# A change to a kernel

A Trainium2 kernel in raw Bass. Each change is traced through the code before it is run; then its result is given, and at the end why.

## The inputs

From the reference program:

~~~python
D_MODEL = 1024
BATCH = 1
SEQ = 2048
DEPTH = 1
CHUNK = 64
PLE_DIM = 256
CONV_DIM = 512
CONV_WIDTH = 31
N_HEADS = 8
N_KV_HEADS = 2
HEAD_DIM = 64
ATTN_DIM = N_HEADS * HEAD_DIM
KV_DIM = N_KV_HEADS * HEAD_DIM
GROUP = N_HEADS // N_KV_HEADS
WINDOW = 128
WINDOW_CHUNKS = WINDOW // CHUNK
ROPE_THETA = 10000.0
D_FF = 2816
FFN_CONV_WIDTH = 3
N_BRANCHES = 2
EPS = 1e-6
IN_DIM = 2 * CONV_DIM + ATTN_DIM + 2 * KV_DIM + N_BRANCHES * D_MODEL
kernel_name = "hybrid_conformer_swa_sink_gated_block"
_drawn_inputs = setup_inputs
def setup_inputs(seed: int = 0) -> dict:
    key = jax.random.key(seed)
    ks = jax.random.split(key, 24)
    L, D = DEPTH, D_MODEL
    gain = lambda k, n: 1.0 + _normal(k, (L, n), 0.05)
    return {
        "x": _normal(ks[0], (BATCH, SEQ, D), 1.0),
        "p": _normal(ks[1], (DEPTH, BATCH, SEQ, PLE_DIM), 1.0),
        "positions": (jnp.arange(SEQ, dtype=jnp.int32)[None, :]
                      + jax.random.randint(ks[2], (BATCH, 1), 0, 1024, dtype=jnp.int32)),
        "g_pre_mix": gain(ks[3], D),
        "w_in": _normal(ks[4], (L, D, IN_DIM), D ** -0.5),
        "conv_dw_w": _normal(ks[5], (L, CONV_WIDTH, CONV_DIM), CONV_WIDTH ** -0.5),
        "conv_dw_b": _normal(ks[6], (L, CONV_DIM), 0.02),
        "conv_ln_g": gain(ks[7], CONV_DIM),
        "conv_ln_b": _normal(ks[8], (L, CONV_DIM), 0.02),
        "w_conv_out": _normal(ks[9], (L, CONV_DIM, D), CONV_DIM ** -0.5),
        "attn_sinks": _normal(ks[10], (L, N_HEADS), 1.0),
        "w_attn_out": _normal(ks[11], (L, ATTN_DIM, D), ATTN_DIM ** -0.5),
        "w_out": _normal(ks[12], (L, D, D), D ** -0.5),
        "g_post_mix": gain(ks[13], D),
        "g_pre_ffn": gain(ks[14], D),
        "w_up": _normal(ks[15], (L, D, 2 * D_FF), D ** -0.5),
        "ffn_dw_w": _normal(ks[16], (L, FFN_CONV_WIDTH, D_FF), FFN_CONV_WIDTH ** -0.5),
        "ffn_dw_b": _normal(ks[17], (L, D_FF), 0.02),
        "w_down": _normal(ks[18], (L, D_FF, D), D_FF ** -0.5),
        "g_post_ffn": gain(ks[19], D),
        "w_ple": _normal(ks[20], (L, PLE_DIM, D), PLE_DIM ** -0.5),
        "w_ple_gate": _normal(ks[21], (L, D, D), D ** -0.5),
    }
def setup_inputs(seed=0):
    import zlib
    import numpy as np
    out = dict(_drawn_inputs(seed))
    spreads = {}
    factors = {'conv_ln_b': 3.695, 'attn_sinks': 8.0, 'ffn_dw_b': 5.066}
    for name, (base, spread) in spreads.items():
        noise = np.random.default_rng([zlib.crc32(name.encode()), seed]).standard_normal(out[name].shape)
        drawn = base * np.exp(spread * noise) if base else spread * noise
        out[name] = __import__('jax').numpy.asarray(drawn.astype(out[name].dtype))
    for name, factor in factors.items():
        out[name] = (out[name] * factor).astype(out[name].dtype)
    return out
~~~

## The kernel

This version passes the check below. Parts that the changes do not touch are left out, as marked.

~~~python
from contextlib import ExitStack
import numpy as np
import concourse.bass as bass
from concourse import mybir
F32 = mybir.dt.float32
F32R = mybir.dt.float32r
I32 = mybir.dt.int32
ALU = mybir.AluOpType
ACT = mybir.ActivationFunctionType
AX = mybir.AxisListType
ds = bass.ds
P = 128
D = 1024
# ... lines 14 to 17 left out
KD_ = D // P
# ... lines 19 to 24 left out
PAIRS = HEADS // 2
CH = 64
# ... lines 27 to 29 left out
FB = (0, 8, 16, NF)
FN = 8
PLE = 256
NP = PLE // P
EPS = 1e-6
SCALE = HD ** -0.5
SLOTS = 3
B_GLU = 0
# ... lines 38 to 56 left out
EARLY = 1
EARLY_TILES = 4
# ... lines 59 to 79 left out
ORDER = block_order()
PLACE = {cb: n for n, cb in enumerate(ORDER)}
# ... lines 82 to 86 left out
for _n, (_c, _b) in enumerate(ORDER):
# ... lines 88 to 91 left out
    _loads[_n % SLOTS] += 16 if _fresh else 32
    _stores[_n % SLOTS] += 32 if _fresh else 0
    LOADED.append(_loads[_n % SLOTS])
    STORED.append(_stores[_n % SLOTS])
assert len(ORDER) == NB * CHUNKS and _count == NB
def ple_first_tile(c):
    return EARLY_TILES if c == EARLY else 0
def ple_count(c, j):
    return sum(KD_ - ple_first_tile(i) for i in range(c)) + j + 1 - ple_first_tile(c)
COLS = {}
def _col(name, n):
# ... lines 103 to 109 stand in the diff
def norm_order():
    order = [(X, 0), (LN, 0)]
    for c in range(CHUNKS):
        if c + 1 < CHUNKS:
            order.append((X, c + 1))
# ... lines 115 to 125 left out
LAST_DIRECT = (POST, CHUNKS - 1), (PF, CHUNKS - 1)
# ... lines 127 to 132 left out
TWO_PI = 2 * np.pi
C1 = 6.28125
C2 = float(np.floor((TWO_PI - C1) * 2 ** 20) / 2 ** 20)
C3 = float(np.float32(TWO_PI - C1 - C2))
MAGIC = 1.5 * 2 ** 23
PI_IN = 3.1415925
def build_kernel(nc, x, p, positions, weights, columns, identity, split_weights, ple_early, out):
    with ExitStack() as ctx:
# ... lines 141 to 146 left out
        def sb(name, shape, dt, at=None):
            n = 4 * int(np.prod(shape[1:]))
            return nc.alloc_sbuf_tensor_at(name, shape, dt, offset=region(n) if at is None else at)
        K = 1024
        w_hi = sb("w_hi", [P, SLOTS, 8, P], F32R)
        at = region(SLOTS * 4 * K)
        w_lo = sb("w_lo", [P, SLOTS, 8, P], F32R, at)
        w_stage = sb("w_stage", [P, SLOTS, 8, P], F32, at)
        u_hi = sb("u_hi", [P, KD_, T], F32R)
        u_lo = sb("u_lo", [P, KD_, T], F32R)
        at = region(32 * K)
        ca_hi = sb("ca_hi", [P, KD_, T], F32R, at)
        ca_lo = sb("ca_lo", [P, KD_, T], F32R, at + 16 * K)
        f_hi = sb("f_hi", [P, FN, T], F32R, at)
        f_lo = sb("f_lo", [P, FN, T], F32R, at + 16 * K)
        ple_first = sb("ple_first", [P, 6, T], F32, at + 16 * K)
        ple_rest = sb("ple_rest", [P, 2, T], F32, at + 8 * K)
        at = region(32 * K)
# ... lines 165 to 167 left out
        at = region(16 * K)
        gate_a = sb("gate_a", [P, KD_, T], F32, at)
        acc = sb("acc", [P, KD_, T], F32, at)
        at = region(4 * (NC * (HALO + T) + NC * T))
# ... lines 172 to 182 left out
        at = region(2 * K)
        v_feat = sb("v_feat", [P, T], F32, at)
        r_last = sb("r_last", [P, T], F32, at)
        at = region(8 * K)
# ... lines 187 to 191 left out
        at = region(4 * K)
        sin_t = sb("sin_t", [P, T], F32, at)
        cos_t = sb("cos_t", [P, T], F32, at + 2 * K)
        trig = sb("trig", [P, 2, T], F32, at)
        at = region(4 * K)
# ... lines 197 to 201 left out
        at = region(4 * K)
# ... lines 203 to 206 left out
        at = region(6 * K)
        angle = sb("angle", [P, T], F32, at)
        turns = sb("turns", [P, T], F32, at + 2 * K)
        pos_i = sb("pos_i", [P, T], I32, at + 4 * K)
        at = region(4 * K)
# ... lines 212 to 214 left out
        p_feat = sb("p_feat", [P, NP, T], F32, at)
        u_tmp = sb("u_tmp", [P, 2, T], F32, at)
        at = region(2 * K)
# ... lines 218 to 221 left out
        r_row = sb("r_row", [P, T], F32)
        ident = sb("ident", [P, P], F32)
        ones = sb("ones", [P, P], F32)
# ... lines 225 to 230 stand in the diff
        s_m = sb("s_m", [P, 2 * PAIRS], F32, at + 32 * 1)
        s_neg = sb("s_neg", [P, 2 * PAIRS], F32, at + 32 * 2)
        s_sink = sb("s_sink", [P, 2 * PAIRS], F32, at + 32 * 3)
# ... lines 234 to 236 left out
        ps = ctx.enter_context(nc.psum_tensor("ps", [P, 8, T], F32))
        BC = 7
        GLU_BANK = (1, 3), (0, 2), (1, 3), (4, 5)
        XS = 5
        EARLY_BANK = 1, 0, 2, XS
# ... lines 242 to 254 left out
        def column(name, i=0):
            first, n = COLS[name]
            return col[:, first + i:first + i + 1]
        def column_range(name):
            first, n = COLS[name]
            return col[:, first:first + n]
        def ffn_weight(k):
            return column_range("ffn_w").rearrange("p (t k) -> p t k", k=3)[:, :, k]
        def four(ap):
            return ap.rearrange("p (t n) -> p t n", t=TT)
        def sum_bank(kind, c):
# ... lines 266 to 271 stand in the diff
            q = t // 8
            return B_UP[q] + 2 * (t - FB[q])
        def up_bank(t):
# ... lines 275 to 289 left out
        ident_loaded = sem("ident_loaded")
        const_loaded, xh_loaded, pos_loaded, p_loaded, out_stored = map(
            sem, ("const_loaded", "xh_loaded", "pos_loaded", "p_loaded", "out_stored"))
        x_loaded = [sem(f"x_loaded_{t}") for t in range(TT)]
        w_loaded = [sem(f"w_loaded_{i}") for i in range(SLOTS)]
        w_stored = [sem(f"w_stored_{i}") for i in range(SLOTS)]
        setup = sem("setup")
        block_done = sem("block_done")
        w_hi_ready = sem("w_hi_ready")
        w_lo_ready = sem("w_lo_ready")
        u_scaled, u_hi_ready, u_lo_ready = map(sem, ("u_scaled", "u_hi_ready", "u_lo_ready"))
        row_root, row_square, row_step, bc_ready, s_hi_ready, s_lo_ready = map(
            sem, ("row_root", "row_square", "row_step", "bc_ready", "s_hi_ready", "s_lo_ready"))
        sq_ready, ss_added, ss_zeroed, ssum_done = map(sem, ("sq_ready", "ss_added", "ss_zeroed", "ssum_done"))
        trig_step, trig_ready, trig_done = map(sem, ("trig_step", "trig_ready", "trig_done"))
        glu_sig, glu_done, halo_in, halo_out, conv_tap = map(sem, ("glu_sig", "glu_done", "halo_in", "halo_out", "conv_tap"))
        rope_swapped, rope_step, rope_done, k_halo, v_out, vt_done, v_step, v_ready = map(
            sem, ("rope_swapped", "rope_step", "rope_done", "k_halo", "v_out", "vt_done", "v_step", "v_ready"))
        qk_done, sm_step, sm_ready, exp_done, pn_step, pn_ready, t_done, pt_ready, \
            pv_done, ao_hi, ao_lo, gate_a_ready = map(sem, (
                "qk_done", "sm_step", "sm_ready", "exp_done", "pn_step", "pn_ready",
                "t_done", "pt_ready", "pv_done", "ao_hi", "ao_lo", "gate_a_ready"))
        ln_summed, mean_ready, ln_centred, ln_scaled, silu_ready, c_hi, c_lo = map(
            sem, ("ln_summed", "mean_ready", "ln_centred", "ln_scaled", "silu_ready", "c_hi", "c_lo"))
        gate_b_ready, part_a_ready, merged, yt_ready, y_hi_ready, y_lo_ready, y2_out = map(
            sem, ("gate_b_ready", "part_a_ready", "merged", "yt_ready", "y_hi_ready", "y_lo_ready", "y2_out"))
        mid_step, h_mid, u2_ready, u2_hi, u2_lo = map(sem, ("mid_step", "h_mid", "u2_ready", "u2_hi", "u2_lo"))
        r_ready, gate_scaled, val_scaled = map(sem, ("r_ready", "gate_scaled", "val_scaled"))
        halo_kept, edge_step, edge_ready, tap0_ready, tap1_done, conv3_done, gelu_ready, ft_ready, f_hi_ready, f_lo_ready = map(
            sem, ("halo_kept", "edge_step", "edge_ready", "tap0_ready", "tap1_done", "conv3_done", "gelu_ready", "ft_ready",
                  "f_hi_ready", "f_lo_ready"))
        dn_first, dn_acc, dn_tile, p_hi, p_lo = map(
# ... lines 322 to 330 stand in the diff
        @block.sync
        def _(sp):
            def load_x(c, k):
                sp.dma_start(x_in[:, 2 * k:2 * k + 2], x[c, :, 2 * k:2 * k + 2]).then_inc(x_loaded[k], 16)
            def load_h(c, k):
                sp.dma_start(h[:, 2 * k:2 * k + 2], x[c, :, 2 * k:2 * k + 2]).then_inc(xh_loaded, 16)
            def load_positions(c):
                sp.dma_start(pos_i[:, :], positions[0:1, ds(c * T, T)].broadcast_to([P, T])).then_inc(pos_loaded, 16)
            def load_block(n):
                b = ORDER[n][1]
                slot = n % SLOTS
                if n >= SLOTS:
                    sp.wait_ge(block_done, n - SLOTS + 1)
                    if FRESH[n - SLOTS]:
                        sp.wait_ge(w_stored[slot], STORED[n - SLOTS])
                if FRESH[n]:
                    sp.dma_start(w_stage[:, slot].rearrange("p k n -> p (k n)"), weights[b]).then_inc(w_loaded[slot], 16)
                else:
                    sp.dma_start(w_hi[:, slot].bitcast(F32).rearrange("p k n -> p (k n)"),
                                 split_weights[b, 0]).then_inc(w_loaded[slot], 16)
                    sp.dma_start(w_lo[:, slot].bitcast(F32).rearrange("p k n -> p (k n)"),
                                 split_weights[b, 1]).then_inc(w_loaded[slot], 16)
            def store_block(n):
                b = ORDER[n][1]
                slot = n % SLOTS
                sp.wait_ge(w_lo_ready, FRESH[n])
                sp.dma_start(split_weights[b, 0],
                             w_hi[:, slot].bitcast(F32).rearrange("p k n -> p (k n)")).then_inc(w_stored[slot], 16)
                sp.dma_start(split_weights[b, 1],
# ... lines 360 to 367 stand in the diff
                    store_block(n - (SLOTS - 1))
                rows_with = (GB_BLOCK[7], AT_BLOCK[3], CV_BLOCK[0], CV_BLOCK[1]) if c == 0 else range(B_MRG + 9, B_MRG + 9 + TT)
                if c + 1 < CHUNKS and b in rows_with:
                    sp.wait_ge(silu_ready, (c + 1) * NC)
                    load_x(c + 1, rows_with.index(b))
                if c and 0 <= b - (B_MRG + 2) < TT:
                    sp.wait_ge(out_stored, c * 16 * KD_)
                    load_h(c, b - (B_MRG + 2))
                if c + 1 == CHUNKS and b == B_WO:
                    sp.wait_ge(c_lo, CHUNKS * NC)
                    sp.dma_start(p_feat[:, :, :], p[c]).then_inc(p_loaded, 16)
                if b == B_UP[0] + SLOTS + 3:
                    sp.wait_ge(u2_lo, c * KD_ + KD_)
                    sp.dma_start(p_feat[:, :, :], p[c]).then_inc(p_loaded, 16)
                    if c + 1 < CHUNKS:
                        load_positions(c + 1)
                if n >= SLOTS and ORDER[n - SLOTS] == (EARLY, B_DN[2] + 5):
# ... lines 385 to 391 stand in the diff
                        load_h(0, 2 * (n - PLACE[1, B_GLU + 1]) + k)
                if n == SLOTS - 1:
                    load_positions(0)
                    sp.dma_start(ident[:, :], identity).then_inc(ident_loaded, 16)
                    store_block(0)
        @block.gpsimd
        def _(pool):
            for n in range(len(ORDER)):
                if FRESH[n]:
                    slot = n % SLOTS
                    pool.wait_ge(w_loaded[slot], LOADED[n])
                    nc.gpsimd.tensor_copy(w_hi[:, slot], w_stage[:, slot]).then_inc(w_hi_ready, 1)
                    pool.wait_ge(w_hi_ready, FRESH[n])
                    for k in range(0, 8, 2):
                        last = nc.gpsimd.tensor_tensor(w_lo[:, slot, k:k + 2], w_stage[:, slot, k:k + 2],
# ... lines 407 to 409 left out
        def _(act):
            copy = nc.scalar.activation
            act.wait_ge(setup, SETUPS)
            def done(c, b):
                act.wait_ge(block_done, PLACE[c, b] + 1)
            def square(kind, c, j, src, slot):
                q = SQ_AT[kind, c] + j
                act.wait_ge(ss_added, q + 1)
                copy(sq[:, slot], src, ACT.Square).then_inc(sq_ready, 1)
            def sum_round(kind, c):
                count = NC if kind == LN else KD_ - 1 if (kind, c) in LAST_DIRECT else KD_
                act.wait_ge(ss_added, SQ_AT[kind, c] + count + 2)
                copy(s_hi[:, :], ssum[:, :], ACT.Copy).then_inc(s_hi_ready, 1)
            def mean_round(c):
                act.wait_ge(ln_summed, (c + 1) * (NC - 1))
                copy(s_hi[:, :], ssum[:, :], ACT.Copy).then_inc(mean_hi, 1)
            def sum_root(kind, c, count):
# ... lines 427 to 433 stand in the diff
            def x_squares(c, first, end):
                for j in range(first, end):
                    act.wait_ge(x_loaded[j // 2], (c + 1) * 16)
                    square(X, c, j, x_in[:, j], j % 2)
            def x_norm(c):
                x_squares(c, 0, KD_)
                sum_root(X, c, D)
            def u_tile(c, f):
                if c and f == 0:
                    done(c - 1, GB_BLOCK[KD_ - 1])
                act.wait_ge(u_scaled, c * KD_ + f + 1)
                copy(u_hi[:, f], scaled(c, f), ACT.Copy).then_inc(u_hi_ready, 1)
            def glu_gate(c, j):
                done(c, B_GLU + 2 * j + 1)
                if j >= 2:
                    act.wait_ge(glu_done, c * NC + j - 1)
# ... lines 450 to 455 stand in the diff
            def rope_swap(c, j):
                done(c, B_QKV + j)
                if j >= 2:
                    act.wait_ge(rope_done, c * (PAIRS + 1) + j - 1)
                for q in range(4):
                    last = copy(rope_b[32 * q:32 * q + 32, j % 2], ps[32 * (q ^ 1):32 * (q ^ 1) + 32, qk_bank(c, j)],
                                ACT.Copy)
                last.then_inc(rope_swapped, 1)
            def value_out(c):
                done(c, B_QKV + PAIRS + 1)
                copy(v_feat[:, :], ps[:, V_BANK], ACT.Copy).then_inc(v_out, 1)
            def value_rows(c):
# ... lines 468 to 470 left out
                copy(v_odd[:, :, :], v_new, ACT.Copy).then_inc(v_step, 1)
                act.wait_ge(v_step, c + 1)
                copy(v_even[0:CH, 0:TT], v_new[0:CH], ACT.Copy)
                copy(v_even[CH:P, 1:TT + 1], v_new[CH:P], ACT.Copy).then_inc(v_ready, 1)
# ... lines 475 to 537 left out
            def out_copy(c, j):
                copy(acc[:, j], ps[:, WO_BANK[j]], ACT.Copy).then_inc(y2_out, 1)
# ... lines 540 to 542 left out
            def u2_tile(c, j):
                act.wait_ge(u2_ready, c * KD_ + j + 1)
                copy(y_hi[:, j], u2_tmp[:, j % 2], ACT.Copy).then_inc(u2_hi, 1)
            def h_split(c, j):
                act.wait_ge(h_mid, c * KD_ + j + 1)
                copy(y_hi[:, j], h[:, j], ACT.Identity, bias=0.0, scale=column("g_pre_ffn", j)).then_inc(u2_hi, 1)
            def up(c, t):
# ... lines 550 to 554 left out
                copy(g_conv[:, t % 2], ps[:, up_bank(t)[0]], ACT.Identity, bias=column("ffn_b", t),
                     scale=column("ffn_w", 3 * t + 2)).then_inc(tap0_ready, 1)
                act.wait_ge(conv3_done, 2 * item)
                copy(g_act[:, t % 2], g_conv[:, t % 2], ACT.Gelu_apprx_tanh).then_inc(gelu_ready, 1)
            def up_round(c, t):
# ... lines 560 to 562 left out
                copy(f_hi[:, t % 8], f_tmp[:, t % 2], ACT.Copy).then_inc(f_hi_ready, 1)
            def first_down(c):
                for j in range(KD_):
                    done(c, dn_done(0, j))
                    copy(acc[:, j], ps[:, dn_bank(0, j)], ACT.Copy).then_inc(dn_first, 1)
            def h3_tile(c, j):
# ... lines 569 to 576 stand in the diff
                    act.wait_ge(early_done, j + 1)
                else:
                    done(EARLY, B_WP)
                copy(h[:, KD_ - EARLY_TILES + j], ps[:, EARLY_BANK[j]], ACT.Copy).then_inc(early_out, 1)
            def ple_evict(c, j):
# ... lines 582 to 585 left out
                copy(ple_tile(c, j), ps[:, ple_bank(c, j)], ACT.Copy).then_inc(ple_out, 1)
            def ple_gate(c, j):
                done(c, B_PG + max(j, 3))
                if j >= 2:
                    act.wait_ge(ple_mul, c * KD_ + j - 1)
                copy(ple_sg[:, j % 2], ps[:, PG_BANK[j]], ACT.Sigmoid).then_inc(ple_sig, 1)
            warm_root()
            for k in range(TT):
# ... lines 594 to 606 stand in the diff
                glu_gate(0, j)
            sines(0)
            for j in range(PAIRS + 1):
                rope_swap(0, j)
# ... lines 611 to 757 left out
        def _(pe):
            pe.wait_ge(setup, SETUPS)
            def ready(c, b):
                n = PLACE[c, b]
                if FRESH[n]:
                    pe.wait_ge(w_lo_ready, FRESH[n])
                else:
                    pe.wait_ge(w_loaded[n % SLOTS], LOADED[n])
            def product(bank, c, b, kk, hi, lo, start, stop):
                slot = PLACE[c, b] % SLOTS
# ... lines 768 to 770 left out
            def rounded_there(c, b):
                pe.wait_ge(w_hi_ready, FRESH[PLACE[c, b]])
            def by_rounded(bank, c, b, kk, hi, lo, start):
                slot = PLACE[c, b] % SLOTS
                nc.tensor.matmul(bank, w_hi[:, slot, kk], hi, start=start, stop=False)
                nc.tensor.matmul(bank, w_hi[:, slot, kk], lo, start=False, stop=False)
            def by_remainder(bank, c, b, kk, hi, stop):
                return nc.tensor.matmul(bank, w_lo[:, PLACE[c, b] % SLOTS, kk], hi, start=False, stop=stop)
            def full_block(c, b, bank, hi, lo, between=None, at=4):
                if FRESH[PLACE[c, b]]:
                    rounded_there(c, b)
                    for k in range(8):
                        if k == at and between is not None:
                            between()
                        by_rounded(ps[:, bank], c, b, k, hi[:, k], lo[:, k], k == 0)
                    ready(c, b)
                    for k in range(8):
                        last = by_remainder(ps[:, bank], c, b, k, hi[:, k], k == 7)
                    last.then_inc(block_done, 1)
                    return
                ready(c, b)
                for k in range(8):
                    if k == at and between is not None:
# ... lines 794 to 800 stand in the diff
                        if 2 * i == n and between is not None:
# ... lines 802 to 820 stand in the diff
                    if k == 4 and between is not None:
                        between()
                    if k % (8 // n) == 0:
                        ready(c, b + k * n // 8)
                    slot, first = PLACE[c, b + k * n // 8] % SLOTS, k * n % 8
                    pe.wait_ge(hi_there, count + k + 1)
                    for o in range(n):
                        nc.tensor.matmul(ps[:, banks[o]], w_hi[:, slot, first + o], hi[:, k], start=(k == 0), stop=False)
                        nc.tensor.matmul(ps[:, banks[o]], w_lo[:, slot, first + o], hi[:, k], start=False, stop=False)
                    pe.wait_ge(lo_there, count + k + 1)
                    for o in range(n):
                        last = nc.tensor.matmul(ps[:, banks[o]], w_hi[:, slot, first + o], lo[:, k], start=False,
                                                stop=(k == 7))
                    if (k + 1) * n % 8 == 0:
                        last.then_inc(block_done, 1)
# ... lines 836 to 838 left out
            def token_sums(kind, c):
                bank = ps[:, sum_bank(kind, c)]
                if summed_in_parts((kind, c)):
# ... lines 842 to 845 left out
                    nc.tensor.matmul(bank, ones_r[:, :], s_lo[:, :], start=False, stop=True).then_inc(ssum_done, 1)
                else:
                    pe.wait_ge(ss_added, SQ_AT[kind, c] + (NC if kind == LN else KD_) + 2)
                    nc.tensor.matmul(bank, ones[:, :], ssum[:, :], start=True, stop=True).then_inc(ssum_done, 1)
# ... lines 850 to 859 left out
            def sums_of_last(kind, c):
                pe.wait_ge(sq_ready, SQ_AT[kind, c] + KD_)
                nc.tensor.matmul(ps[:, BC], ones[:, :], sq[:, (KD_ - 1) % 2], start=False, stop=True).then_inc(ssum_done, 1)
# ... lines 863 to 873 stand in the diff
                if c == 0:
                    pe.wait_ge(ident_loaded, 16)
                pe.wait_ge(v_out, c + 1)
# ... lines 877 to 879 left out
            def scores(c, i):
# ... lines 881 to 883 left out
                for s in range(2):
                    for b in range(2):
                        for g in range(2):
                            rows = ds(CH * g, CH)
# ... lines 888 to 894 left out
            def attend(c, i):
                for n in range(2):
# ... lines 897 to 900 left out
                    full_block(c, B_GA + 2 * i + n, GA_BANK + n, u_hi, u_lo,
                               between=(lambda: value_rows(0)) if c == i == n == 0 else None)
# ... lines 903 to 959 left out
            def conv_outs(c, i):
# ... lines 961 to 973 left out
                for k in range(NC):
                    pe.wait_ge(c_lo, c * NC + k + 1)
                    for n in range(2):
                        bank = ps[:, cv_bank(c, i)[n]]
# ... lines 978 to 1008 left out
            def down(c, q, between=None):
                count = FB[q + 1] - FB[q]
# ... lines 1011 to 1043 left out
                for j in range(2 if paired else 0, KD_):
# ... lines 1045 to 1047 left out
                    if c == 0 and count == 8:
                        full_block(c, B_DN[q] + j, dn_bank(q, j), f_hi, f_lo)
                        continue
                    for k in range(count):
                        if (count * j + k) % 8 == 0:
                            ready(c, B_DN[q] + (count * j + k) // 8)
                        at, last = part(j, k)
                        if at % 8 == 7:
                            last.then_inc(block_done, 1)
                        elif k == count - 1:
                            last.then_inc(dn_tile, 1)
            def early_tiles():
# ... lines 1060 to 1073 stand in the diff
                    if k == NP - 1:
                        last.then_inc(early_done if j + 1 < EARLY_TILES else block_done, 1)
            def ple_tiles(c, first, end, between=None):
                for j in range(first, end):
                    if j % 4 == 0:
                        ready(c, B_WP + j // 4)
                    if j - 2 >= ple_first_tile(c):
                        pe.wait_ge(ple_out, ple_count(c, j - 2))
                    for k in range(NP):
                        last = product(ps[:, ple_bank(c, j)], c, B_WP + j // 4, (NP * j + k) % 8, f_hi[:, FN - NP + k],
                                       f_lo[:, FN - NP + k], k == 0, k == NP - 1)
# ... lines 1085 to 1095 left out
            for j in range(NC):
                pe.wait_ge(early_out, (1, 3, 3, 4)[j])
                glu_pair(0, j)
            queries_keys(0)
            for c in range(CHUNKS):
# ... lines 1101 to 1134 left out
                for j in range(4, KD_):
                    if c and more and WO_BANK[j] == XS:
                        pe.wait_ge(row_step, 2 * SUM_AT[X, c + 1] + 1)
                    full_block(c, B_WO + j, WO_BANK[j], y_hi, y_lo,
                               at=6,
                               between=(lambda: sums_but_last(POST, c)) if not more and j == KD_ - 1 else None)
# ... lines 1141 to 1194 left out
                by_tile(c, B_PG, PG_BANK[0:4], y_hi, y_lo, h3_hi, h3_lo, c * KD_,
                        between=(lambda: value_rows(c + 1)) if more else None)
# ... lines 1197 to 1210 left out
        def _(dve):
            V = nc.vector
            dve.sem_inc(ss_added, 2)
            V.memset(ones[:, :], 1.0).then_inc(setup, 1)
            V.memset(prev_bias[:, :], -1e30).then_inc(setup, 1)
            V.memset(kT[:, :], 0.0).then_inc(setup, 1)
            V.memset(v_even[:, :, :], 0.0).then_inc(setup, 1)
# ... lines 1218 to 1223 stand in the diff
                dve.wait_ge(block_done, PLACE[c, b] + 1)
            def sum_rest(kind, c):
                dve.wait_ge(s_hi_ready, PART_AT[kind, c] + 1)
                V.tensor_tensor(s_lo[:, :], ssum[:, :], s_hi[:, :].bitcast(F32), ALU.subtract).then_inc(s_lo_ready, 1)
            def token_norm(kind, c, count):
                at = SUM_AT[kind, c]
                if rounded_with_root((kind, c)):
                    sum_rest(kind, c)
                dve.wait_ge(ssum_done, at + 1)
                if (kind, c) in LAST_DIRECT:
                    dve.sem_inc(ss_added, 1)
                dve.wait_ge(row_root, at + 1)
                step, there = ssum[:, :], r_row[:, :] if kind == X else ps[:, BC]
                if (kind, c) == (X, 0):
                    step = there = ps[:, FIRST_ROOT]
                V.tensor_scalar(step, ps[:, sum_bank(kind, c)], -0.5 / count, -0.5 * EPS, ALU.mult, ALU.add).then_inc(row_step, 1)
                dve.wait_ge(row_step, 2 * at + 1)
                dve.wait_ge(row_square, at + 1)
                V.tensor_tensor(step, step, sq[:, 0], ALU.mult).then_inc(row_step, 1)
                dve.wait_ge(row_step, 2 * at + 2)
                V.scalar_tensor_tensor(there, step, 1.5, r_row[:, :], ALU.add, ALU.mult).then_inc(bc_ready, 1)
                dve.wait_ge(bc_ready, at + 1)
            def zero_sum():
                V.memset(ssum[:, :], 0.0).then_inc(ss_zeroed, 1)
            def add_square(kind, c, j):
# ... lines 1249 to 1252 left out
                V.tensor_tensor(ssum[:, :], ssum[:, :], sq[:, j % 2], ALU.add).then_inc(ss_added, 1)
# ... lines 1254 to 1260 left out
            def square_pair(k):
                dve.wait_ge(x_loaded[k], 16)
                V.tensor_tensor(h[:, TT + k], x_in[:, 2 * k + 1], x_in[:, 2 * k + 1], ALU.mult).then_inc(x_odd, 1)
                dve.wait_ge(x_odd, k + 1)
                dve.wait_ge(x_even, k + 1)
                V.tensor_tensor(h[:, k], h[:, k], h[:, TT + k], ALU.add).then_inc(x_pair, 1)
            def u_tile(c, f):
                V.scalar_tensor_tensor(scaled(c, f), x_in[:, f], column("g_pre_mix", f),
                                       r_row[:, :] if c else ps[:, FIRST_ROOT], ALU.mult, ALU.mult).then_inc(u_scaled, 1)
            def u_rest(c, f):
                dve.wait_ge(u_hi_ready, c * KD_ + f + 1)
                V.tensor_tensor(u_lo[:, f], scaled(c, f), u_hi[:, f].bitcast(F32), ALU.subtract).then_inc(u_lo_ready, 1)
            def u_pair(c, f):
                for n in (f, f + 1):
                    if n >= 2:
                        dve.wait_ge(u_lo_ready, c * KD_ + n - 1)
                    u_tile(c, n)
# ... lines 1278 to 1280 left out
            def trig_link(ins):
                trig_steps[0] += 1
                ins.then_inc(trig_step, 1)
                dve.wait_ge(trig_step, trig_steps[0])
            def angle_start(c):
                dve.wait_ge(pos_loaded, c * 16 + 16)
                trig_link(V.tensor_copy(angle[:, :], pos_i[:, :]))
# ... lines 1288 to 1303 stand in the diff
            conv_chunk = [0]
            def tap(j):
                t = next_tap[j]
# ... lines 1307 to 1309 left out
                first, last, bank = next((f, l, b) for f, (l, b) in zip((0,) + tuple(r[0] + 1 for r in runs), runs) if t <= l)
                dst = ps[:, bank] if t < last else conv_acc[:, j]
                old = ps[:, bank] if t > first else conv_acc[:, j]
                if t == 0:
                    if j >= 2:
                        dve.wait_ge(conv_tap, last_tap[j - 2])
                    V.tensor_scalar(dst, src, column("conv_w", j * TAPS), column("conv_b", j),
                                    ALU.mult, ALU.add).then_inc(conv_tap, 1)
                else:
                    dve.wait_ge(conv_tap, max(last_tap[j], last_tap[j - 2]) if j >= 2 and t == first else last_tap[j])
                    V.scalar_tensor_tensor(dst, src, column("conv_w", t + j * TAPS), old, ALU.mult,
                                           ALU.add).then_inc(conv_tap, 1)
                tapped[0] += 1
                last_tap[j] = tapped[0]
            def taps(n):
                for _ in range(n):
                    pair = (0, 1) if next_tap[1] < TAPS else (2, 3)
                    j = min(pair, key=lambda j: next_tap[j])
                    if next_tap[j] < TAPS:
                        tap(j)
# ... lines 1330 to 1372 left out
            def score_maxima(c, i):
                scores = ps[:, SC:SC + 2].rearrange("p g (n k) -> p (g n) k", k=P)
                dve.wait_ge(qk_done, c * SUB // 2 + i + 1)
                if c == 0 and i == 0:
                    for g in range(2):
                        first = scores[:, 4 * g:4 * g + 2, CH:]
                        last = V.tensor_tensor(first, first, prev_bias[:, :].unsqueeze(1).broadcast_to([P, 2, CH]), ALU.add)
                    sm_link(last)
                sm_link(V.tensor_reduce(s_max[:, :], scores, AX.X, ALU.max))
                sm_link(V.scalar_tensor_tensor(s_m[:, :], s_max[:, :], SCALE, column_range("sinks"), ALU.mult, ALU.max))
                V.tensor_tensor(s_sink[:, :], column_range("sinks"), s_m[:, :], ALU.subtract)
# ... lines 1384 to 1463 left out
            def merge_conv(i):
                done(0, CV_BLOCK[i])
                banks = cv_bank(0, i)
# ... lines 1467 to 1543 left out
            def add_down(c, q, j):
# ... lines 1545 to 1548 left out
                if q == 2 and j % 4 != 3 and not (j == 0 and c + 1 == CHUNKS):
                    tiles = [t for t in range(KD_) if t % 4 != 3]
                    dve.wait_ge(dn_tile, c * len(tiles) + tiles.index(j) + (1 if c + 1 < CHUNKS else 0))
                else:
                    done(c, dn_done(q, j))
                V.tensor_tensor(acc[:, j], acc[:, j], ps[:, dn_bank(q, j)], ALU.add).then_inc(dn_acc, 1)
# ... lines 1555 to 1562 left out
            def ple_add(c, j):
                item = c * KD_ + j + 1
                dve.wait_ge(ple_sig, item)
                if j < ple_first_tile(c):
                    dve.wait_ge(early_loaded, 16)
# ... lines 1568 to 1571 left out
                V.tensor_tensor(ple_t[:, j % 2], ple_tile(c, j), ple_sg[:, j % 2], ALU.mult).then_inc(ple_mul, 1)
                dve.wait_ge(ple_mul, item)
                V.tensor_tensor(h[:, j], h[:, j], ple_t[:, j % 2], ALU.add).then_inc(out_ready, 1)
            zero_sum()
# ... lines 1576 to 1583 stand in the diff
            angle_start(0)
            glu(0, 0)
            dve.wait_ge(glu_done, 1)
            dve.wait_ge(early_out, EARLY_TILES)
            for t in range(12):
                tap(0)
            glu(0, 1)
            dve.wait_ge(glu_done, 2)
# ... lines 1592 to 1606 stand in the diff
                for i in range(SUB // 2):
                    attend(c, i)
                if c == 0:
                    dve.wait_ge(gate_a_ready, KD_)
                    taps(14)
# ... lines 1612 to 1782 left out
    return np.take(w, order, axis=axis)
def weight_stream(w_in, w_conv_out, w_attn_out, w_out, w_up, w_down, w_ple, w_ple_gate):
    tiles = []
    w_attn_out = across_groups(w_attn_out, 0)
    def column_of(w, n, rows=None):
        tiles.extend(_tiles(w, rows or range(w.shape[0] // P), [n] * (len(rows) if rows else w.shape[0] // P)))
    def by_tile(w, columns):
        for k in range(8):
            for n in columns:
                tiles.extend(_tiles(w, [k], [n]))
# ... lines 1793 to 1798 left out
    first = 2 * NC
# ... lines 1800 to 1833 left out
def column_array(g_pre_mix, conv_dw_w, conv_dw_b, conv_ln_g, conv_ln_b, g_post_mix, g_pre_ffn, ffn_dw_w, ffn_dw_b,
# ... lines 1835 to 1837 left out
    def taps(w):
        return w.T.reshape(-1, P, w.shape[0]).transpose(1, 0, 2).reshape(P, -1)
    half = HD // 2
    inv_freq = (10000.0 ** (-np.arange(half) / half)).astype(np.float32)
    sign = np.where(np.arange(P) % HD < half, -1.0, 1.0).astype(np.float32)
    parts = {
        "g_pre_mix": cols(g_pre_mix), "conv_w": taps(conv_dw_w), "conv_b": cols(conv_dw_b), "ln_g": cols(conv_ln_g),
        "ln_b": cols(conv_ln_b), "g_post_mix": cols(g_post_mix), "g_pre_ffn": cols(g_pre_ffn), "ffn_w": taps(ffn_dw_w),
        "ffn_b": cols(ffn_dw_b), "g_post_ffn": cols(g_post_ffn),
# ... lines 1847 to 1853 stand in the diff
    return np.ascontiguousarray(rows.reshape(CHUNKS, T, -1, P).transpose(0, 3, 2, 1))
def kernel(x, p, positions, g_pre_mix, w_in, conv_dw_w, conv_dw_b, conv_ln_g, conv_ln_b, w_conv_out, attn_sinks,
           w_attn_out, w_out, g_post_mix, g_pre_ffn, w_up, ffn_dw_w, ffn_dw_b, w_down, g_post_ffn, w_ple, w_ple_gate):
    import concourse.bacc as bacc
    from concourse.bass_utils import run_bass_kernel_spmd
    n = {k: np.asarray(v) for k, v in locals().items() if k not in ("bacc", "run_bass_kernel_spmd")}
    arrays = {
        "x": by_chunk(n["x"][0]),
        "p": by_chunk(n["p"][0, 0]),
        "positions": np.ascontiguousarray(n["positions"]),
# ... lines 1864 to 1879 left out
~~~

## The check

Each version is built for the chip and then run in the instruction-level simulator with its race detector on. The run must end, and the outputs must be finite and agree with the reference within bounds. A version can fail by a data race, a semaphore race, a deadlock, NaN or inf, wrong values, a read of memory that it has not written, or a refusal by the build. The simulator fills memory that was never written with NaN and refuses most reads of bytes that still belong to an earlier tile.

## Change 1, to the kernel above

~~~diff
--- before.py
+++ after.py
@@ -103,7 +103,7 @@
     COLS[name] = sum(w for _, w in COLS.values()), n
 for _name, _n in (("g_pre_mix", KD_), ("conv_w", NC * TAPS), ("conv_b", NC), ("ln_g", NC), ("ln_b", NC),
                   ("g_post_mix", KD_), ("g_pre_ffn", KD_), ("ffn_w", NF * 3), ("ffn_b", NF), ("g_post_ffn", KD_),
-                  ("sinks", 2 * PAIRS), ("inv_freq", 1), ("sin_sign", 1), ("half_pi", 1), ("eps", 1)):
+                  ("sinks", 2 * PAIRS), ("inv_freq", 1), ("sin_sign", 1), ("half_pi", 1)):
     _col(_name, _n)
 NCOL = sum(w for _, w in COLS.values())
 X, LN, POST, PRE, PF = range(5)
@@ -225,6 +225,7 @@
         ones_r = sb("ones_r", [P, P], F32R)
         col = sb("col", [P, NCOL], F32)
         prev_bias = sb("prev_bias", [P, CH], F32)
+        eps_col = sb("eps_col", [P, 1], F32)
         warmed = sb("warmed", [P, 1], F32)
         at = region(32 * 7)
         s_max = sb("s_max", [P, 2 * PAIRS], F32, at)
@@ -266,6 +267,8 @@
             return BC if kind != X else 6 if c == 1 else XS
         def scaled(c, f):
             return u_tmp[:, f % 2] if c else ps[:, FIRST_U[f % 2]]
+        def turned_by(c):
+            return trig[:, 0] if c else ps[:, GLU_BANK[2][0]]
         def sem(name):
             return ctx.enter_context(nc.semaphore(name))
         def up_block(t):
@@ -322,9 +325,11 @@
             sem, ("dn_first", "dn_acc", "dn_tile", "p_hi", "p_lo"))
         h3_step, h3_mid, h3_hi, h3_lo, ple_done, ple_out, ple_sig, ple_mul, out_ready = map(
             sem, ("h3_step", "h3_mid", "h3_hi", "h3_lo", "ple_done", "ple_out", "ple_sig", "ple_mul", "out_ready"))
-        SETUPS = 7
-        early_p, early_hi, early_lo, early_done, early_out, early_stored, early_loaded = map(
-            sem, ("early_p", "early_hi", "early_lo", "early_done", "early_out", "early_stored", "early_loaded"))
+        SETUPS = 8
+        early_p = [sem(f"early_p_{k}") for k in range(NP)]
+        angle_size = sem("angle_size")
+        early_hi, early_lo, early_done, early_out, early_stored, early_loaded = map(
+            sem, ("early_hi", "early_lo", "early_done", "early_out", "early_stored", "early_loaded"))
         x_even, x_odd, x_pair = map(sem, ("x_even", "x_odd", "x_pair"))
         ones_rounded, mean_hi, mean_lo = map(sem, ("ones_rounded", "mean_hi", "mean_lo"))
         block = ctx.enter_context(nc.Block())
@@ -360,8 +365,10 @@
                              w_lo[:, slot].bitcast(F32).rearrange("p k n -> p (k n)")).then_inc(w_stored[slot], 16)
             for t in range(TT):
                 load_x(0, t)
+            load_block(0)
+            for k in range(NP):
+                sp.dma_start(p_feat[:, k], p[EARLY, :, k]).then_inc(early_p[k], 16)
             sp.dma_start(col[:, :], columns).then_inc(const_loaded, 16)
-            sp.dma_start(p_feat[:, :, :], p[EARLY]).then_inc(early_p, 16)
             for n in range(len(ORDER)):
                 c, b = ORDER[n]
                 if n >= SLOTS and FRESH[n - (SLOTS - 1)]:
@@ -385,7 +392,8 @@
                     sp.wait_ge(early_stored, 16)
                     sp.wait_ge(block_done, n - SLOTS + 1)
                     sp.dma_start(ple_first[:, 0:EARLY_TILES].rearrange("p j t -> p (j t)"), ple_early).then_inc(early_loaded, 16)
-                load_block(n)
+                if n:
+                    load_block(n)
                 if 0 <= n - PLACE[1, B_GLU + 1] < TT // 2:
                     sp.wait_ge(y_lo_ready, KD_)
                     for k in range(2):
@@ -427,7 +435,7 @@
                 if rounded_with_root((kind, c)):
                     sum_round(kind, c)
                 act.wait_ge(ssum_done, SUM_AT[kind, c] + 1)
-                copy(r_row[:, :], ps[:, sum_bank(kind, c)], ACT.Abs_reciprocal_sqrt, bias=column("eps"),
+                copy(r_row[:, :], ps[:, sum_bank(kind, c)], ACT.Abs_reciprocal_sqrt, bias=eps_col[:, :],
                      scale=1.0 / count).then_inc(row_root, 1)
                 act.wait_ge(row_root, SUM_AT[kind, c] + 1)
                 copy(sq[:, 0], r_row[:, :], ACT.Square).then_inc(row_square, 1)
@@ -450,6 +458,9 @@
                 copy(glu_sg[:, j % 2], ps[:, GLU_BANK[j][1]], ACT.Sigmoid).then_inc(glu_sig, 1)
             def sines(c):
                 act.wait_ge(trig_ready, c * 2 + 1)
+                if c == 0:
+                    copy(trig[:, 1], turned_by(0), ACT.Abs).then_inc(angle_size, 1)
+                    act.wait_ge(angle_size, 1)
                 copy(cos_t[:, :], trig[:, 1], ACT.Sin, bias=column("half_pi"), scale=-1.0).then_inc(trig_done, 1)
                 act.wait_ge(trig_ready, c * 2 + 2)
                 copy(sin_t[:, :], trig[:, 0], ACT.Sin, scale=column("sin_sign")).then_inc(trig_done, 1)
@@ -569,8 +580,8 @@
                 act.wait_ge(h3_mid, c * KD_ + j + 1)
                 copy(y_hi[:, j], h[:, j], ACT.Copy).then_inc(h3_hi, 1)
             def early_round():
-                act.wait_ge(early_p, 16)
                 for k in range(NP):
+                    act.wait_ge(early_p[k], 16)
                     copy(f_hi[:, FN - NP + k], p_feat[:, k], ACT.Copy).then_inc(early_hi, 1)
             def early_evict(j):
                 if j + 1 < EARLY_TILES:
@@ -594,13 +605,12 @@
                 act.wait_ge(x_loaded[k], 16)
                 copy(h[:, k], x_in[:, 2 * k], ACT.Square).then_inc(x_even, 1)
             early_round()
+            sum_root(X, 0, D)
             act.wait_ge(const_loaded, 16)
-            sum_root(X, 0, D)
-            u_tile(0, 0)
-            for f in range(1, KD_):
+            for f in range(KD_):
                 u_tile(0, f)
-                if f <= EARLY_TILES:
-                    early_evict(f - 1)
+                for j in (((0,), (1,), (), (2,), (3,)) + ((),) * 3)[f]:
+                    early_evict(j)
             act.wait_ge(early_out, EARLY_TILES)
             act.dma_start(ple_early, h[:, KD_ - EARLY_TILES:].rearrange("p j t -> p (j t)")).then_inc(early_stored, 16)
             for j in range(NC):
@@ -794,7 +804,7 @@
                         between()
                     last = product(ps[:, bank], c, b, k, hi[:, k], lo[:, k], k == 0, k == 7)
                 last.then_inc(block_done, 1)
-            def by_tile(c, b, banks, hi, lo, hi_there, lo_there, count, between=None):
+            def by_tile(c, b, banks, hi, lo, hi_there, lo_there, count, between=None, run=8):
                 n = len(banks)
                 if FRESH[PLACE[c, b]]:
                     for i in range(n):
@@ -802,19 +812,21 @@
                             between()
                         ks = range(i * 8 // n, (i + 1) * 8 // n)
                         rounded_there(c, b + i)
-                        for k in ks:
-                            first = k * n % 8
-                            slot = PLACE[c, b + i] % SLOTS
-                            pe.wait_ge(hi_there, count + k + 1)
-                            for o in range(n):
-                                nc.tensor.matmul(ps[:, banks[o]], w_hi[:, slot, first + o], hi[:, k], start=(k == 0), stop=False)
-                            pe.wait_ge(lo_there, count + k + 1)
-                            for o in range(n):
-                                nc.tensor.matmul(ps[:, banks[o]], w_hi[:, slot, first + o], lo[:, k], start=False, stop=False)
-                        ready(c, b + i)
-                        for k in ks:
-                            for o in range(n):
-                                last = by_remainder(ps[:, banks[o]], c, b + i, k * n % 8 + o, hi[:, k], k == 7)
+                        for at in ks[::run]:
+                            rows = range(at, min(at + run, ks[-1] + 1))
+                            for k in rows:
+                                first = k * n % 8
+                                slot = PLACE[c, b + i] % SLOTS
+                                pe.wait_ge(hi_there, count + k + 1)
+                                for o in range(n):
+                                    nc.tensor.matmul(ps[:, banks[o]], w_hi[:, slot, first + o], hi[:, k], start=(k == 0), stop=False)
+                                pe.wait_ge(lo_there, count + k + 1)
+                                for o in range(n):
+                                    nc.tensor.matmul(ps[:, banks[o]], w_hi[:, slot, first + o], lo[:, k], start=False, stop=False)
+                            ready(c, b + i)
+                            for k in rows:
+                                for o in range(n):
+                                    last = by_remainder(ps[:, banks[o]], c, b + i, k * n % 8 + o, hi[:, k], k == 7)
                         last.then_inc(block_done, 1)
                     return
                 for k in range(8):
@@ -863,11 +875,13 @@
             def glu_pair(c, j, between=None):
                 if j == 2:
                     pe.wait_ge(glu_done, c * NC + 1)
-                by_tile(c, B_GLU + 2 * j, GLU_BANK[j], u_hi, u_lo, u_hi_ready, u_lo_ready, c * KD_, between)
+                by_tile(c, B_GLU + 2 * j, GLU_BANK[j], u_hi, u_lo, u_hi_ready, u_lo_ready, c * KD_, between, run=2 if c == j == 0 else 8)
             def queries_keys(c):
                 for j in range(PAIRS + 1):
                     if c == 0:
                         pe.wait_ge(glu_done, (2, 2, 3, 3, 4)[j])
+                    if c == 0 and j == 2:
+                        pe.wait_ge(trig_done, 2)
                     full_block(c, B_QKV + j, qk_bank(c, j), u_hi, u_lo)
                 full_block(c, B_QKV + PAIRS + 1, V_BANK, u_hi, u_lo)
             def value_rows(c):
@@ -1060,14 +1074,17 @@
                 slot = PLACE[EARLY, B_WP] % SLOTS
                 tiles = [(j, k, ps[:, EARLY_BANK[j]]) for j in range(EARLY_TILES) for k in range(NP)]
                 rounded_there(EARLY, B_WP)
-                pe.wait_ge(early_hi, NP)
-                for j, k, bank in tiles:
-                    if EARLY_BANK[j] == XS:
+                for group in (range(EARLY_TILES - 1), (EARLY_TILES - 1,)):
+                    if EARLY_TILES - 1 in group:
                         pe.wait_ge(row_step, 2 * SUM_AT[X, 0] + 1)
-                    nc.tensor.matmul(bank, w_hi[:, slot, NP * j + k], f_hi[:, FN - NP + k], start=k == 0, stop=False)
-                pe.wait_ge(early_lo, NP)
-                for j, k, bank in tiles:
-                    nc.tensor.matmul(bank, w_hi[:, slot, NP * j + k], f_lo[:, FN - NP + k], start=False, stop=False)
+                    for k in range(NP):
+                        pe.wait_ge(early_hi, k + 1)
+                        for j in group:
+                            nc.tensor.matmul(ps[:, EARLY_BANK[j]], w_hi[:, slot, NP * j + k], f_hi[:, FN - NP + k], start=k == 0, stop=False)
+                    for k in range(NP):
+                        pe.wait_ge(early_lo, k + 1)
+                        for j in group:
+                            nc.tensor.matmul(ps[:, EARLY_BANK[j]], w_hi[:, slot, NP * j + k], f_lo[:, FN - NP + k], start=False, stop=False)
                 ready(EARLY, B_WP)
                 for j, k, bank in tiles:
                     last = by_remainder(bank, EARLY, B_WP, NP * j + k, f_hi[:, FN - NP + k], k == NP - 1)
@@ -1218,6 +1235,7 @@
             V.memset(conv_halo[:, :, :], 0.0).then_inc(setup, 1)
             V.memset(ffn_halo[:, :, :], 0.0).then_inc(setup, 1)
             V.memset(s_den[:, :, :], 0.0).then_inc(setup, 1)
+            V.memset(eps_col[:, :], EPS).then_inc(setup, 1)
             dve.wait_ge(setup, SETUPS)
             V.tensor_copy(ones_r[:, :], ones[:, :]).then_inc(ones_rounded, 1)
             def done(c, b):
@@ -1288,16 +1306,22 @@
                 trig_link(V.tensor_scalar(angle[:, :], angle[:, :], column("inv_freq"), None, ALU.mult))
                 trig_link(V.tensor_scalar(turns[:, :], angle[:, :], float(1 / TWO_PI), None, ALU.mult))
                 trig_link(V.tensor_scalar(turns[:, :], turns[:, :], MAGIC, -MAGIC, ALU.add, ALU.add))
-            def angle_rest():
-                r = trig[:, 0]
+            def angle_rest(c):
+                r = turned_by(c)
                 trig_link(V.scalar_tensor_tensor(r, turns[:, :], -C1, angle[:, :], ALU.mult, ALU.add))
                 trig_link(V.scalar_tensor_tensor(r, turns[:, :], -C2, r, ALU.mult, ALU.add))
-                trig_link(V.scalar_tensor_tensor(r, turns[:, :], -C3, r, ALU.mult, ALU.add))
+                last = V.scalar_tensor_tensor(r, turns[:, :], -C3, r, ALU.mult, ALU.add)
+                if c == 0:
+                    last.then_inc(trig_ready, 1)
+                    dve.wait_ge(trig_ready, 1)
+                    V.tensor_scalar(trig[:, 0], r, PI_IN, -PI_IN, ALU.min, ALU.max).then_inc(trig_ready, 1)
+                    return
+                trig_link(last)
                 V.scalar_tensor_tensor(trig[:, 1], r, -1.0, r, ALU.mult, ALU.max).then_inc(trig_ready, 1)
                 V.tensor_scalar(r, r, PI_IN, -PI_IN, ALU.min, ALU.max).then_inc(trig_ready, 1)
             def angles(c):
                 angle_start(c)
-                angle_rest()
+                angle_rest(c)
             tapped = [0]
             last_tap = [0] * NC
             next_tap = [0] * NC
@@ -1576,8 +1600,8 @@
             for k in range(TT):
                 square_pair(k)
             early_rest()
+            token_norm(X, 0, D)
             dve.wait_ge(const_loaded, 16)
-            token_norm(X, 0, D)
             for f in range(0, KD_, 2):
                 u_pair(0, f)
             glu_halo(0)
@@ -1592,15 +1616,16 @@
             taps(12)
             glu(0, 2)
             taps(12)
-            angle_rest()
+            angle_rest(0)
             glu(0, 3)
             glu_keep(0)
             key_halo(0)
             taps(8)
             for j in range(PAIRS):
                 rope(0, j)
-                taps(4 if j + 1 < PAIRS else 6)
+                taps(4)
             rope(0, PAIRS)
+            taps(2)
             for c in range(CHUNKS):
                 more = c + 1 < CHUNKS
                 score_maxima(c, 0)
@@ -1847,7 +1872,6 @@
         "sinks": np.repeat(np.repeat(attn_sinks.reshape(2, 1, 2, 2), 2, axis=1).reshape(8, 2).T, CH, axis=0),
         "inv_freq": np.tile(inv_freq, P // half)[:, None], "sin_sign": sign[:, None],
         "half_pi": np.full((P, 1), np.pi / 2, np.float32),
-        "eps": np.full((P, 1), EPS, np.float32),
     }
     return np.ascontiguousarray(np.concatenate([parts[n] for n in COLS], axis=1))
 def by_chunk(rows):
~~~

### Trace

**Step 1, the hunks.**
- COLS loses "eps". New SBUF `eps_col` [P,1]. New name `turned_by(0)` = ps bank GLU_BANK[2][0] = 1.
- SETUPS goes from 7 to 8. `early_p` becomes two semaphores, and `angle_size` is new.
- SP: `load_block(0)` is hoisted, p_feat is loaded per k, and the columns load comes last.
- ACT: the root bias is `eps_col`. `sines(0)` gains an Abs from bank 1 into trig[:,1]. `early_round` waits per k. `const_loaded` moves behind `sum_root`, and evictions are reordered.
- PE: `by_tile` gains `run`, `queries_keys` gains a `trig_done` wait, and `early_tiles` is regrouped.
- DVE: memset of `eps_col`, `angle_rest(c)` through PSUM, `const_loaded` moved behind `token_norm`, and two taps moved.
- Host: the eps column is removed.

**Step 2, eps_col and setup.** The printed memsets with `.then_inc(setup, 1)` are ones, prev_bias, kT, v_even, conv_halo, ffn_halo and s_den, which is 7; eps_col makes 8. ACT opens with `act.wait_ge(setup, SETUPS)`, so `bias=eps_col[:, :]` reads written bytes. NCOL and the host `for n in COLS` shrink together. `region` is left out; growth is a few bytes. Counting the printed names gives about 120 semaphores, under the 256 on the core, of which some are reserved.

**Step 3, moved const_loaded.** Does anything before the new wait read `col`? On ACT, `sum_root(X,0,D)` uses `eps_col` and `1.0 / count`. On DVE, `token_norm` uses immediates only. The first column read is `column("g_pre_mix", f)` in `u_tile`, behind `dve.wait_ge(const_loaded, 16)`. ACT's first printed column read after this point is `half_pi` in `sines`, also behind its wait.

**Step 4, SP.** `load_block(0)` has n < SLOTS, so it has no waits. In the loop `if n:` skips index 0, so w_loaded[0] is raised once for block 0. `store_block(0)` at n == SLOTS-1 is unchanged. `by_chunk` yields [CHUNKS, P, NP, T], so `p[EARLY, :, k]` is [P,T] and matches p_feat[:,k]. Each half has its own semaphore, so value 16 means that half has landed. `early_rest` is left out; if it waits on early_hi it is ordered through ACT.

**Step 5, early_tiles.** Group (0,1,2) has banks 1, 0, 2. For k=0 it waits early_hi 1 and issues hi with start; for k=1 it waits 2. The lo products follow at early_lo 1 and 2. Group (3,) waits row_step 1 and then does bank 5 likewise, start only at k=0. The remainder loop covers all 8 pairs and stops at k=1. Each bank gets one start, before its other products. Could the row_step wait deadlock? ACT's `sum_root` and DVE's `token_norm` need `ssum_done` and no early eviction. DVE runs `early_rest` before `token_norm`, needing only ACT's rounding. No cycle in the printed lines. The position of the X sums on PE is left out.

**Step 6, evictions.** The tuple has length 8. f=0 runs evict 0, f=1 evict 1, f=2 none, f=3 evict 2, f=4 evict 3. Evict 0 waits early_done 1, raised by the remainder of tile 0, which needs only row_step 1 and w_lo. PE's `glu_pair(0,0)` comes after `early_tiles` and waits early_out 1; pair 1 waits 3, pair 3 waits 4. Evict 0 writes h[:,4], which held an odd square. It follows `u_tile(0,0)`, hence u_scaled 1, hence `token_norm` and every pair sum on DVE.

**Step 7, by_tile.** With run=2 and n=2, i=0 has ks 0..3 and groups (0,1), (2,3); i=1 has 4..7 with groups (4,5), (6,7). At k=2 `first` is 4, and the remainder uses k*n%8+o = 4,5. Start occurs only at k=0 and stop only at the remainder of k=7, the last product of each bank. `last.then_inc` stands after the `at` loop, one per block. With run=8 there is a single group; for n=4, i=3, ks is 6,7 and rows is range(6, min(14,8)), the old order. Waiting `ready` earlier needs Pool only, not this block's completion.

**Step 8, angle chain in bank 1.** `glu(0,2)` reads bank 1, then come 12 taps and `angle_rest(0)`. The first operation reads turns and angle from SBUF and writes bank 1; the next two read turns (SBUF) and r (PSUM), so each has one PSUM tensor input with an fp32 output. Two trig_links wait on trig_step; the third operation raises trig_ready to 1, and `dve.wait_ge(trig_ready, 1)` covers the clip's read. The clip raises it to 2, so the per-chunk count of 2 holds for `c * 2 + 1`. trig_steps skips exactly the increment not made.

Is bank 1 still owned by PE? Pair 2 is finished before `glu(0,2)`. Pair 3 uses 4 and 5. `qk_bank` is left out. The waits (2,2,3,3,4) let j=0,1 run before pair 2's banks are free, so those cannot be bank 1 in a passing version; j=2 and later wait trig_done 2. The second trig_done requires the clip (trig_ready 2) and follows the completed Abs (angle_size 1). The taps' PSUM `runs` are left out.

**Step 9, ACT side.** trig[:,1] and cos_t share bytes (at + 2K). Abs writes them, `angle_size` 1 is awaited, then Sin works in place. sin_t is trig[:,0] and waits for the clip. |r| equals the old max(-r, r), so values agree. Is the trig_done wait cyclic? ACT reaches `sines(0)` after glu_gate 0..3, which need PE pairs issued before the queries and glu_done 1 and 2. DVE raises both before `angle_rest`. No cycle.

**Step 10, two readers of bank 1.** trig_ready 1 can release ACT's Abs and DVE's clip together, both reading bank 1 on all partitions. The Trainium skill's PSUM page counts ACT and DVE reads in one bank and quadrant as a collision on silicon, read against read included. No line orders them. ACT may arrive later, after glu_gate(0,3), but nothing guarantees it. As bytes, the two accesses are reads only and give no data hazard. Whether the race detector reports bank sharing between reads is not shown. This stays open as the one real suspicion.

**Step 11, taps.** The old sequence was 8 + 4·3 + 6 = 26; the new is 8 + 4·4 + 2 = 26. The last two move behind `rope(0, PAIRS)` on the same engine, with their conv_tap waits intact.

**Step 12, weighing.** Counts, starts and stops, and first reads hold. The riskiest new access is the chain in bank 1. Against PE it is closed by `pe.wait_ge(trig_done, 2)`; against the Abs, as far as writes go, by trig_ready 1. The unordered pair of reads is possible trouble on a detector that counts reads, and would be a B. The forecast is a pass, with that reservation.

Verdict before the run: it passes the check (chance of passing: 76 in 100).

### Result

The version failed with a data race.

~~~text
PsumBankConflict: PSUM bank conflict (core 0): Activation READ(ps) and the earlier DVE READ(ps) both use PSUM bank 1, partitions 0-31, and nothing orders them: the earlier instruction is DVE instruction #87 and engine Activation is only synchronized with DVE instructions through #86.
Prior Instruction I-19351 : DVE TensorScalarPtr wait:S[trig_ready]>=1 out=[dt.float32@trig_85_set:[[1024, 128], [1, 512]]] in=[dt.float32@ps_set+512:[[4096, 128], [1, 512]], 3.1415925, -3.1415925] op0=AluOpType.min reverse0=False op1=AluOpType.max reverse1=False apply_transpose=False is_tensor_scalar_addr=False is_scalar_tensor_tensor=False is_tensor_tensor_scan=False negate_second_output=False  update:S[trig_ready]++1
Current Instruction I-2945 : ACT Activation wait:S[trig_ready]>=1 out=[dt.float32@trig_85_set+512:[[1024, 128], [1, 512]]] in=[dt.float32@ps_set+512:[[4096, 128], [1, 512]], 0, 1, 0] func=ActivationFunctionType.Abs  update:S[angle_size]++1
~~~

## Trying a fix

Step 10 found this fault. DVE's prior read, #87, is the clip in `angle_rest(0)`; the current Activation read is the Abs. Waiting `trig_ready` 1 covers only #86. The clip must wait `angle_size` 1, which also puts later DVE work behind the Abs.

~~~diff
--- before.py
+++ after.py
@@ -1315,4 +1315,5 @@
                     last.then_inc(trig_ready, 1)
                     dve.wait_ge(trig_ready, 1)
+                    dve.wait_ge(angle_size, 1)
                     V.tensor_scalar(trig[:, 0], r, PI_IN, -PI_IN, ALU.min, ALU.max).then_inc(trig_ready, 1)
                     return
~~~

Only the Abs raises `angle_size`, so the clip's read of bank 1 follows the Abs's completed read. The new risk is a cycle, but ACT reaches the Abs through `glu_gate(0, 3)`, which needs `glu_done` 2 and PE's pair 3, all supplied without the clip. No count changes. A conflict between the taps' left-out PSUM banks or `qk_bank` and the new use of bank 1 could still show, as the first stop may have hidden it. Chance of passing: 85 in 100.

The patched version passed the check.

The run confirms that the wait on `angle_size` orders both reads of bank 1, with no cycle and no further fault; the patched version was not run on a chip. It cures the fault and keeps the chain in PSUM. It gives up overlap: the clip and all later DVE work stand behind the Abs, and so behind `glu_gate(0, 3)`. The clip did not have to be the one to wait: making the Abs wait for `trig_ready` 2 would order the same two reads.

## Why change 1 failed

The deciding rule is on the Trainium skill's PSUM page: two engines on one bank and quadrant collide, reads against reads included, with wrong data and status 1004. Before the change r was `trig[:, 0]` in SBUF, DVE itself made the absolute value, and ACT's first `Sin` read SBUF, so no bank was shared. A chip would be harmed whenever the two reads overlap; that is not run here.

The trace in hindsight. Step 10 found the exact pair and the rule, then set it aside: "As bytes, the two accesses are reads only and give no data hazard", and "Whether the race detector reports bank sharing between reads is not shown." The printed check names a data race without saying whether bank sharing between reads counts as one, but the skill page counts ScalarE-read with VectorE-read as a collision, and that was reason enough to forecast a failure. Step 12 then forecast a pass over a pair of reads that no line orders, on the assumption that a detector might skip reads.

Step 8 called the chain in bank 1 sound against PE and took up no other engine. Step 12's "against the Abs, as far as writes go" answers a byte question where the bank is the unit. Step 5's "needing only ACT's rounding" describes `early_rest`, whose body is not printed, as fact. Step 6's "needs only row_step 1 and w_lo" is too short: on PE the remainder of tile 0 also stands behind the waits for `early_hi` 2 and `early_lo` 2. Neither led to the failure. The recounts of setups (8), taps (26) and matmul groups hold, and the patched version passed with all of them unchanged.

To carry over. When a change moves an intermediate from SBUF to PSUM, list every engine that reads or writes its bank, and check that any two accesses from different engines to the same bank and quadrant are ordered; two reads conflict as well. One semaphore value that releases two of them, as here, is one way to miss this.
